# A change to a kernel

A Trainium2 kernel in Tile for eight cores. Each change is traced through the code before it is run; then its result is given, and at the end why.

## The inputs

From the reference program:

~~~python
D_MODEL = 1024
BATCH = 1
SEQ = 1024
DEPTH = 1
A_WIDTH = 256
A_GROUPS = 4
A_GDIM = A_WIDTH // A_GROUPS
CHUNK = 128
B_WIDTH = 256
POOL_WINDOWS = (2, 4, 8, 16)
B_GROUPS = len(POOL_WINDOWS)
B_GDIM = B_WIDTH // B_GROUPS
C_HEADS = 4
C_HEAD_DIM = 64
C_VDIM = 2 * C_HEAD_DIM
C_QK_WIDTH = C_HEADS * 2 * C_HEAD_DIM
C_V_WIDTH = C_HEADS * C_VDIM
Q_BLOCK = 128
N_BUCKETS = 32
MAX_EXACT = 16
MAX_DISTANCE = 128
IN_COLS = 2 * A_WIDTH + B_WIDTH + 2 * C_QK_WIDTH + C_V_WIDTH
N_BRANCH = 3
D_FF = 2816
CONV_WIDTH = 3
EPS = 1e-6
kernel_name = 'hybrid_gated_parallel_block'
_drawn_inputs = setup_float32
def setup_float32(seed: int = 0) -> dict:
    key = jax.random.key(0)
    ks = jax.random.split(key, 24)
    L, D = DEPTH, D_MODEL
    def nrm(k, shape, scale):
        return jax.random.normal(k, shape, jnp.float32) * scale
    def gain(k, shape):
        return 1.0 + nrm(k, shape, 0.05)
    return {
        'x': nrm(ks[0], (BATCH, SEQ, D), 1.0),
        'attn_norm_g': gain(ks[1], (L, D)),
        'w_in': nrm(ks[2], (L, D, IN_COLS), D ** -0.5),
        'w_gate': nrm(ks[3], (L, D, N_BRANCH * D), D ** -0.5),
        'b_gate': nrm(ks[4], (L, N_BRANCH * D), 0.01),
        'sgu_ln_g': gain(ks[5], (L, A_WIDTH)),
        'sgu_ln_b': nrm(ks[6], (L, A_WIDTH), 0.01),
        'sgu_w': nrm(ks[7], (L, A_GROUPS, CHUNK, CHUNK), CHUNK ** -0.5),
        'sgu_b': gain(ks[8], (L, A_GROUPS, CHUNK)),
        'proj_a': nrm(ks[9], (L, A_WIDTH, D), A_WIDTH ** -0.5),
        'pool_w': nrm(ks[10], (L, B_GROUPS, B_GDIM, B_GDIM), B_GDIM ** -0.5),
        'pool_scale': gain(ks[11], (L, B_WIDTH)),
        'proj_b': nrm(ks[12], (L, B_WIDTH, D), B_WIDTH ** -0.5),
        'diff_lam': nrm(ks[13], (L, 4, C_HEAD_DIM), 0.1),
        'diff_subln_g': gain(ks[14], (L, C_VDIM)),
        'proj_c': nrm(ks[15], (L, C_V_WIDTH, D), C_V_WIDTH ** -0.5),
        'w_out': nrm(ks[16], (L, D, D), D ** -0.5),
        'ffn_norm_g': gain(ks[17], (L, D)),
        'w_up': nrm(ks[18], (L, D, 2 * D_FF), D ** -0.5),
        'conv_w': nrm(ks[19], (L, CONV_WIDTH, D_FF), CONV_WIDTH ** -0.5),
        'conv_b': nrm(ks[20], (L, D_FF), 0.01),
        'w_down': nrm(ks[21], (L, D_FF, D), D_FF ** -0.5),
        'rel_bias': nrm(ks[22], (N_BUCKETS, C_HEADS), 0.5),
        'final_norm_g': gain(ks[23], (D,)),
    }
def setup_float32(seed=0):
    import zlib
    import numpy as np
    out = dict(_drawn_inputs(seed))
    spreads = {}
    factors = {'b_gate': 8.0,
     'sgu_ln_g': 4.987,
     'sgu_ln_b': 59.285,
     'sgu_b': 3.891,
     'pool_scale': 2.778,
     'diff_lam': 8.0,
     'diff_subln_g': 2.968,
     'conv_b': 24.651,
     'ffn_norm_g': 3.481}
    for name, (base, spread) in spreads.items():
        noise = np.random.default_rng([zlib.crc32(name.encode()), seed]).standard_normal(out[name].shape)
        drawn = base * np.exp(spread * noise) if base else spread * noise
        out[name] = jnp.asarray(drawn.astype(out[name].dtype))
    for name, factor in factors.items():
        out[name] = (out[name] * factor).astype(out[name].dtype)
    return out
def setup_inputs():
    return {k: jnp.asarray(v).astype(jnp.bfloat16) for k, v in setup_float32(0).items()}
~~~

## The kernel

This version passes the check below. Parts that the changes do not touch are left out, as marked.

~~~python
import math
import ml_dtypes
import numpy as np
import concourse.bass as bass
from concourse import mybir
from concourse.kernels.custom_comms.operand import DstId, remote_transfer
from concourse.libnrt import PhysicalAddress, logical_to_physical_core_id
from concourse.replica_groups import get_dma_mask_from_physical
BF = mybir.dt.bfloat16
F32 = mybir.dt.float32
ACT = mybir.ActivationFunctionType
ALU = mybir.AluOpType
AX = mybir.AxisListType
GROUP = [list(range(8))]
NBF = ml_dtypes.bfloat16
NEG = -1e30
def input_shard_spec():
    return {
        "rel_bias": (None, ("core_a", "core_b")),
        "w_down": (None, "hbm", None),
        "conv_w": (None, None, "hbm"),
        "conv_b": (None, "hbm"),
    }
def _bucket(r):
    n = max(r, 0)
    if n < 16:
        return n
    v = 16 + int(np.float32(np.log(np.float32(n) / np.float32(16))) / np.float32(math.log(8.0)) * np.float32(16))
    return min(v, 31)
def _consts():
    cb = np.zeros((128, 448), np.float32)
# ... lines 32 to 37 left out
    oh = np.zeros((2, 33, 512), np.float32)
    for j in range(2):
        for side in range(2):
            for b in range(2):
                delta = 0 if side == 0 else 64 * (2 * j - 1)
                for n in range(127):
                    r = 128 * (1 - b) + delta + 63 - n
                    col = (side * 2 + b) * 128 + n
                    if r < 0:
                        oh[j, 32, col] = 1.0
                    else:
                        oh[j, _bucket(r), col] += 1.0
                        oh[j, 31, col] -= 1.0
    pc = np.zeros((8, 128, 40), np.float32)
    wins = (2, 4, 8, 16)
    for c in range(8):
        for p in range(128):
            for blk in range(2):
                w = wins[2 * blk + p // 64]
                for t in range(16):
                    pc[c, p, blk * 16 + t] = w / min(t + 1, w) if c == 0 else 1.0
                pc[c, p, 37 + blk] = 1.0 / w
            pc[c, p, 32] = 0.0 if c == 0 else 1.0
            odd = c % 2 == 1
            pc[c, p, 33] = 1.0 if odd else 0.0
            pc[c, p, 34] = 1.0 if (not odd and c > 0) else 0.0
            pc[c, p, 35] = 1.0 if (odd and c > 1) else 0.0
            pc[c, p, 36] = 0.0 if odd else 1.0
            pc[c, p, 39] = 0.125
    return cb.astype(NBF), oh.astype(NBF), pc
def _peer(arm, r):
    return logical_to_physical_core_id(arm.logical - arm.logical % 8 + r, arm.node_id_4)
def _mask(arm, a, b):
    return get_dma_mask_from_physical(_peer(arm, a), _peer(arm, b))
def _bits(m):
    return bin(m).count("1")
def kernel(tc, ins, outs):
    nc = tc.nc
    out = outs[0]
    V, S, G, T = nc.vector, nc.scalar, nc.gpsimd, nc.tensor
    cb_np, oh_np, pc_np = _consts()
    cb_d = nc.inline_tensor(cb_np)
    oh_d = nc.inline_tensor(oh_np)
    pc_d = nc.inline_tensor(pc_np)
    pid = nc.partition_id()
    def send(cc, arm, r, dst_rank, src, dst):
        me = arm.logical % 8
        pa = PhysicalAddress.from_phys(_peer(arm, dst_rank))
        m = _mask(arm, me, dst_rank)
        return remote_transfer(dst_ids=[DstId(rid=pa.rid, pnc=pa.pnc)], dma_engine_mask=m, remote_sem=r.sem, src=src, dst=dst)
    def a2a(dst, src):
        with tc.collective(replica_groups=GROUP, shared_outs=[dst[:]], sems=1, alternate_barrier_sems=True) as cc:
            (r,) = cc.sems
            inc = cc.remote_dma_broadcast_einops(dst[:], src[:], remote_sem=r, rearrange="R p S f -> S p R f")
            cc.wait_inc(r, inc, acquire=[dst[:]])
    def pair(dst, src):
        with tc.collective(replica_groups=GROUP, shared_outs=[dst[:]], sems=1, alternate_barrier_sems=True) as cc:
            (r,) = cc.sems
            for arm in tc.SwitchCoreId([mybir.EngineType.Pool], n=128):
                me = arm.logical % 8
                cc.remote_dma_fused([send(cc, arm, r, me ^ 1, src[:], dst[:])])
                n = _bits(_mask(arm, me, me ^ 1))
            cc.wait_inc(r, n, acquire=[dst[:]])
    loads = []
    def after(i, *deps):
        for d in deps:
            tc.add_manual_dep(
                i.ins,
                d.ins.name,
                mybir.DependencyInfo(mybir.DependencyClass.Sync, mybir.DependencyReason.DATA),
                reason="load pacing",
            )
    def order(i, dep):
        tc.add_manual_dep(
            i.ins,
            dep.ins.name,
            mybir.DependencyInfo(mybir.DependencyClass.NoSync, mybir.DependencyReason.SCHED_ONLY),
            reason="queue order",
        )
    last_small = [None]
    def chained(dst, src, dep=None):
        i = nc.sync.dma_start(dst, src)
        if dep is not None:
            after(i, dep)
        if last_small[0] is not None:
            order(i, last_small[0])
        last_small[0] = i
    def load(dst, src, gate=2, dep=None):
        i = nc.sync.dma_start(dst, src)
        if dep is not None:
            after(i, dep)
        if len(loads) >= gate:
            after(i, loads[-gate])
        loads.append(i)
        return i
    with (
        tc.sbuf_pool(name="wt", bufs=1) as wt,
        tc.sbuf_pool(name="sb", bufs=1) as sb,
        tc.sbuf_pool(name="sb2", bufs=2) as sb2,
        tc.tile_pool(name="dr", bufs=1, space=bass.MemoryType.DRAM) as dr,
    ):
        x_sb = sb.tile([128, 1024], BF, name="x_sb")
        cb = sb.tile([128, 448], BF, name="cb")
        prA = sb.tile([8, 128], BF, name="prA")
        prB = sb.tile([72, 128], BF, name="prB")
        pc = sb.tile([128, 40], F32, name="pc")
        xs = sb.tile([128, 4, 1024], BF, name="xs")
        xv = ins["x"][0].rearrange("(m r j t) d -> r j t m d", r=2, j=2, t=64)
        for p in range(2):
            for r in range(2):
                nc.sync.dma_start(xs[64 * r : 64 * r + 64, 2 * p : 2 * p + 2, :], xv[r][bass.ds(pid % 2, 1), :, 2 * p : 2 * p + 2, :].rearrange("o t m d -> (o t) m d"))
        nc.sync.dma_start(x_sb[:], ins["x"][0, bass.ds(pid * 128, 128), :])
        nc.sync.dma_start(cb[:, 0:128], cb_d[:, 0:128])
        nc.scalar.dma_start(prA[:], ins["attn_norm_g"].rearrange("o (k p) -> (o k) p", p=128))
        ident = cb[:, 0:128]
        jmat = cb[0:64, 128:256]
        tri = cb[:, 256:384]
        e2 = cb[:, 384:448]
        mhalf = sb.tile([128, 8], F32, name="mhalf")
        warm = sb.tile([128, 1], F32, name="warm")
        ones = sb.tile([1, 128], BF, name="ones")
        V.memset(mhalf[:], -0.5)
        V.memset(warm[:], 1.0)
        V.memset(ones[:], 1.0)
        dummy = sb.tile([128, 512], BF, name="dummy")
        V.memset(dummy[:], 1.0)
        G.tensor_tensor(warm[:], warm[:], mhalf[:, 0:1], op=ALU.pow)
        warm2 = sb.tile([128, 1], F32, name="warm2")
        S.activation(warm2[:], mhalf[:, 0:1], ACT.Gelu)
        wabA = wt.tile([128, 8, 512], BF, name="wabA", tag="wab0")
        wabB = wt.tile([128, 8, 256], BF, name="wabB", tag="wab1")
        w_in = ins["w_in"][0].rearrange("(k p) n -> p k n", p=128)
        wqkv = wt.tile([128, 3, 8, 128], BF, name="wqkv")
        head = pid // 2
        def load_qkv(i, **kw):
            load(wqkv[:, i, :, :], w_in[:, :, bass.ds(head * 128 + (768 + 512 * i), 128)], **kw)
        sguw = sb.tile([128, 4, 128], BF, name="sguw")
        lng = sb.tile([128, 256], BF, name="lng")
        lnb = sb.tile([128, 256], BF, name="lnb")
        bs = sb.tile([1, 512], BF, name="bs")
        nc.gpsimd.dma_start(bs[:], ins["sgu_b"].rearrange("o g t -> o (g t)"))
        relb = sb.tile([33, 1], BF, name="relb")
        V.memset(relb[:], NEG)
        nc.gpsimd.dma_start(relb[0:32, :], ins["rel_bias"][:, :])
        oh = sb.tile([33, 512], BF, name="oh")
        nc.sync.dma_start(oh[:], oh_d[bass.ds(pid % 2, 1), :, :].rearrange("o p f -> (o p) f"))
        load_qkv(1)
        load_qkv(0)
        dl = sb.tile([128, 256], BF, name="dl")
        pwd = sb.tile([128, 2, 128], BF, name="pwd")
        V.memset(pwd[:], 0.0)
        pwv = ins["pool_w"][0].rearrange("(b g) c d -> g c b d", g=2)
        bgv = ins["b_gate"].rearrange("o (k p) -> (o k) p", p=128)
        rvd = dr.tile([1, 512], BF, name="rvd")
        rvs = sb.tile([1, 512], BF, name="rvs")
        hank = sb.tile([64, 4, 64], BF, name="hank")
        rvap = rvd[:]
        def load_mid(dep, dep1):
            for i in range(2):
                load(wabA[:, 4 * i : 4 * i + 4, :], w_in[:, 4 * i : 4 * i + 4, 0:512])
                order(loads[-1], loads[-2])
            load_qkv(2)
            order(loads[-1], loads[-2])
            order(nc.sync.dma_start(cb[:, 128:448], cb_d[:, 128:448]), loads[-1])
            order(nc.sync.dma_start(dl[:], ins["diff_lam"].rearrange("o a d -> o (a d)").partition_broadcast(128)), loads[-1])
            load(wabB[:], w_in[:, :, 512:768])
            order(loads[-1], loads[-2])
            last_small[0] = loads[-1]
        def load_small(dep):
            wgv = ins["w_gate"][0].rearrange("(k p) n -> p k n", p=128)
            load(wg[0][:], wgv[:, :, bass.ds(head * 256, 256)], dep=dep)
            order(loads[-1], last_small[0])
            last_small[0] = loads[-1]
            chained(sguw[:], ins["sgu_w"][0].rearrange("g t s -> t g s"))
            chained(lng[:], ins["sgu_ln_g"][0:1, :].partition_broadcast(128))
            chained(lnb[:], ins["sgu_ln_b"][0:1, :].partition_broadcast(128))
            for g in range(2):
                q = 64 * g
                chained(pwd[q : q + 64, :, q : q + 64], pwv[g])
            chained(pc[:], pc_d[bass.ds(pid, 1), :, :].rearrange("o p f -> (o p) f"))
        wg = [wt.tile([128, 8, 256], BF, name=f"wg{i}") for i in range(3)]
        pall = wt.tile([128, 8, 1024], BF, name="pall")
        pa, pb, pcw = pall[:, 0:2, :], pall[:, 2:4, :], pall[:, 4:8, :]
        wo = [wt.tile([128, 2, 1024], BF, name=f"wo{i}") for i in range(4)]
        fg = sb.tile([128, 1024], BF, name="fg")
        par = pid % 2
        fgroups = [(0, 2), (2, 2), (4, 2), (6, 2), (8, 3)]
        wup = [[None, None] for _ in fgroups]
# ... lines 226 to 228 left out
        def load_up(gi, half, dep=None):
            f0, nf = fgroups[gi]
            tag = {2: ("wg0", "wg1"), 3: ("wo0", "wo1"), 4: ("wab0", "wab1")}.get(gi, (f"wup{gi}_0", f"wup{gi}_1"))[half]
            w = wt.tile([128, 8, 128 * nf], BF, name=f"wup{gi}_{half}", tag=tag)
            load(w[:], wupv[:, :, bass.ds(par * 1408 + (2816 * half + 128 * f0), 128 * nf)], dep=dep)
            wup[gi][half] = w
        def load_down(gi, dep=None):
            f0, nf = fgroups[gi]
            wd = wt.tile([128, nf, 1024], BF, name=f"wdn{gi}", tag="wo2" if gi == 3 else f"wdn{gi}")
            load(wd[:], wdv[:, f0 : f0 + nf, :], dep=dep)
            wdn[gi] = wd
        def load_rest(dep, dep1):
            wgv = ins["w_gate"][0].rearrange("(k p) n -> p k n", p=128)
            for i in range(1, 3):
                load(wg[i][:], wgv[:, :, bass.ds(head * 256 + 1024 * i, 256)], dep=(None, dep1, None)[i])
                if i == 1:
                    order(loads[-1], last_small[0])
            load(pa, ins["proj_a"][0].rearrange("(k p) n -> p k n", p=128))
            load(pb, ins["proj_b"][0].rearrange("(k p) n -> p k n", p=128))
            pcv = ins["proj_c"][0].rearrange("(k p) n -> p k n", p=128)
            for i in range(2):
                load(pcw[:, 2 * i : 2 * i + 2, :], pcv[:, 2 * i : 2 * i + 2, :])
            wov = ins["w_out"][0].rearrange("(k p) n -> p k n", p=128)
            for i in range(4):
                load(wo[i][:], wov[:, 2 * i : 2 * i + 2, :])
            load_up(0, 0)
            load_up(0, 1)
        def rms(x_ap, rows, name, n_out, eps=1e-6):
            junk = sb.tile([128, 1024], BF, name="junk", tag="junk")
            ss = sb.tile([rows, 1], F32, name=f"ss_{name}")
            rr = sb.tile([rows, 1], F32, name=f"rr_{name}")
            S.activation(junk[0:rows, :], x_ap, ACT.Square, scale=1.0 / 32.0, accum_out=ss[:])
            G.tensor_scalar(ss[:], ss[:], eps, None, op0=ALU.add)
            G.tensor_tensor(rr[:], ss[:], mhalf[0:rows, 0:1], op=ALU.pow)
            return rr
        with (
            tc.sbuf_pool(name="ea", bufs=1) as ea,
            tc.psum_pool(name="psS", bufs=2) as psS,
            tc.psum_pool(name="psM", bufs=2) as psM,
            tc.psum_pool(name="psG", bufs=2) as psGt,
        ):
            def mt(shape, dt=F32):
                return psM.tile(shape, dt, name="m", tag="m")
            def gt(shape, dt=F32):
                return psGt.tile(shape, dt, name="g", tag="g")
            dps = gt([128, 512])
            for i in range(7):
                T.matmul(dps[:], lhsT=dummy[:, 0:128], rhs=dummy[:], start=True, stop=True)
            gps = mt([128, 8], BF)
            T.transpose(gps[:], prA[:], cb[0:8, 0:8])
            ag = sb.tile([128, 8], F32, name="ag")
            V.tensor_copy(ag[:], gps[:])
            dg = sb.tile([128, 5, 128], BF, name="dg")
            ss5 = sb.tile([128, 5], F32, name="ss5")
            r5 = sb.tile([128, 5], F32, name="r5")
            hraw = ea.tile([128, 8, 512], BF, name="hraw")
            hkt = ea.tile([128, 8, 512], BF, name="hkt")
            hT = sb.tile([128, 8, 128], BF, name="hT")
            def sqs(c, src, dep):
                junk = sb.tile([128, 1024], BF, name="junk", tag="junk")
                i = S.activation(junk[:], src, ACT.Square, scale=1.0 / 32.0, accum_out=ss5[:, c : c + 1])
                if dep is not None:
                    order(i, dep)
                return i
            def sqv(c, src, dep):
                junkv = sb.tile([128, 1024], BF, name="junkw", tag="junkw")
                i = V.scalar_tensor_tensor(junkv[:], src, 1.0 / 1024.0, src, op0=ALU.mult, op1=ALU.mult, accum_out=ss5[:, c : c + 1])
                order(i, dep)
                return i
            ls = sqs(0, xs[:, 0, :], None)
            lv = None
            for p in range(2):
                da = psS.tile([128, 4, 256], F32, name="sp", tag="sp")
                db = [(mt, gt)[p]([128, 2, 256]) for _ in range(2)]
                for k in range(8):
                    dst = da[:, k, :] if k < 4 else db[(k - 4) // 2][:, k % 2, :]
                    for m in range(2):
                        lt = T.matmul(dst[:, 128 * m : 128 * m + 128], lhsT=xs[:, 2 * p + m, 128 * k : 128 * k + 128], rhs=ident, start=True, stop=True)
                ts = slice(256 * p, 256 * p + 256)
                i = V.tensor_tensor(hraw[:, 0:4, ts], da[:], ag[:, 0:4].unsqueeze(2).broadcast_to([128, 4, 256]), op=ALU.mult)
                if lv is not None:
                    order(i, lv)
                lv = i
                for k in range(4, 8):
                    i = S.activation(hraw[:, k, ts], db[(k - 4) // 2][:, k % 2, :], ACT.Copy, scale=ag[:, k : k + 1])
                    order(i, ls)
                    ls = i
            cpa = ls
            lv = sqv(2, xs[:, 2, :], sqv(1, xs[:, 1, :], lv))
            ls = sqs(4, x_sb[:], sqs(3, xs[:, 3, :], ls))
            V.tensor_scalar(r5[:], ss5[:], 1e-6, None, op0=ALU.add)
            rpow = G.tensor_tensor(r5[:], r5[:], mhalf[:, 0:5], op=ALU.pow)
            for m in range(5):
                V.tensor_scalar(dg[:, m, :], ident, r5[:, m : m + 1], None, op0=ALU.mult)
            kp = mt([128, 512])
            qp = mt([128, 512])
            last = lt
            for dst, w in ((kp, 1), (qp, 0)):
                for k in range(8):
                    if w == 0 and k == 6:
                        rbp = gt([128, 512])
                        for m in range(4):
                            rbm = T.matmul(rbp[:, 128 * m : 128 * m + 128], lhsT=dummy[:, 0:128], rhs=dg[:, m, :], start=True, stop=True)
                            if m == 0:
                                order(rbm, last)
                        oa = psS.tile([128, 8, 128], F32, name="sp", tag="sp")
                        ob_ = gt([128, 3, 128])
                        for kk_ in range(8):
                            d_ = oa[:, kk_, :] if kk_ < 5 else ob_[:, kk_ - 5, :]
                            last = T.matmul(d_, lhsT=x_sb[:, 128 * kk_ : 128 * kk_ + 128], rhs=dg[:, 4, :], start=True, stop=True)
                            if kk_ == 0:
                                order(last, rbm)
                    qlast = T.matmul(dst[:], lhsT=wqkv[:, w, k, :], rhs=hraw[:, k, :], start=k == 0, stop=k == 7)
                    order(qlast, last)
                    last = qlast
            rb = sb.tile([128, 512], BF, name="rb")
            S.activation(rb[:], rbp[:], ACT.Copy)
            V.tensor_tensor(hT[:, 0:5, :], oa[:, 0:5, :], ag[:, 0:5].unsqueeze(2).broadcast_to([128, 5, 128]), op=ALU.mult)
            for k in range(5, 8):
                S.activation(hT[:, k, :], ob_[:, k - 5, :], ACT.Copy, scale=ag[:, k : k + 1])
            for br in range(3):
                order(S.dma_start(prB[8 + 2 * br : 10 + 2 * br, :], ins["b_gate"].rearrange("o (k p) -> (o k) p", p=128)[bass.ds(head * 2 + 8 * br, 2), :]), cpa)
            order(G.dma_start(prB[14:16, :], ins["pool_scale"].rearrange("o (k p) -> (o k) p", p=128)), rpow)
            order(G.dma_start(prB[0:8, :], ins["ffn_norm_g"].rearrange("o (k p) -> (o k) p", p=128)), rpow)
            order(G.dma_start(prB[16:17, :], ins["diff_subln_g"][:, :]), rpow)
            order(G.dma_start(prB[17:50, :], ins["conv_w"].rearrange("o w (f p) -> (o w f) p", p=128)), rpow)
            order(G.dma_start(prB[50:61, :], ins["conv_b"].rearrange("o (f p) -> (o f) p", p=128)), rpow)
            load_mid(None, None)
            def wabk(k, a, b):
                return wabA[:, k, a:b] if b <= 512 else wabB[:, k, a - 512 : b - 512]
            uvp = psS.tile([128, 2, 512], F32, name="sp", tag="sp")
            up = uvp[:, 0, 0:256].rearrange("p (b t) -> p b t", b=2)
            for b in range(2):
                for k in range(8):
                    order(T.matmul(up[:, b, :], lhsT=wabk(k, 128 * b, 128 * b + 128), rhs=hT[:, k, :], start=k == 0, stop=k == 7), qlast)
            uT = ea.tile([128, 2, 128], BF, name="uT")
            S.activation(uT[:], up, ACT.Gelu)
            vp = uvp[:, 1, 0:256]
            for k in range(8):
                last = T.matmul(vp, lhsT=hT[:, k, :], rhs=wabk(k, 256, 512), start=k == 0, stop=k == 7)
            rvp = gt([1, 512])
            rvm = T.matmul(rvp[:], lhsT=relb[:], rhs=oh[:], start=True, stop=True)
            S.activation(rvs[:], rvp[:], ACT.Copy)
            chained(rvd[:], rvs[:])
            chained(hank[:], bass.AP(tensor=rvap.tensor, offset=rvap.offset, ap=[[1, 64], [128, 4], [1, 64]]))
            vg = ea.tile([128, 256], F32, name="vg")
            gelu1 = S.activation(vg[:], vp, ACT.Gelu)
            zb = ea.tile([128, 2, 144], F32, name="zb")
            zl = ea.tile([128, 2, 16], F32, name="zl")
            zr = ea.tile([128, 2, 16], F32, name="zr")
            V.memset(zr[:], 0.0)
            kk = ea.tile([128, 512], BF, name="kk")
            kp2 = ea.tile([128, 512], BF, name="kp2")
            kv = ea.tile([128, 512], BF, name="kv")
            vp2 = ea.tile([128, 512], BF, name="vp2")
            kev = V.tensor_tensor(kk[:], kp[:], rb[:], op=ALU.mult)
            load_small(kev)
            qbd = ea.tile([128, 8, 128], BF, name="qbd")
            G.memset(qbd[0:64, :, 64:128], 0.0)
            G.memset(qbd[64:128, :, 0:64], 0.0)
            for h in range(2):
                hs = slice(64 * h, 64 * h + 64)
                qd = V.scalar_tensor_tensor(qbd[hs, :, hs], qp[hs, :].rearrange("p (b t) -> p b t", b=8), 0.125, rb[hs, :].rearrange("p (b t) -> p b t", b=8), op0=ALU.mult, op1=ALU.mult)
            hd = qd
            for q in range(4):
                hs = slice(2 * q, 2 * q + 2)
                hd0, hd = hd, V.tensor_tensor(hkt[:, hs, :], hraw[:, hs, :], rb[:].unsqueeze(1).broadcast_to([128, 2, 512]), op=ALU.mult)
                order(hd, hd0)
            vvp = gt([128, 4, 128])
            for m in range(4):
                for k in range(8):
                    vm = T.matmul(vvp[:, m, :], lhsT=hraw[:, k, 128 * m : 128 * m + 128], rhs=wqkv[:, 2, k, :], start=k == 0, stop=k == 7)
                    if m == k == 0:
                        order(vm, last)
            zp = mt([128, 2, 128])
            for b in range(2):
                for k in range(8):
                    T.matmul(zp[:, b, :], lhsT=wabk(k, 512 + 128 * b, 640 + 128 * b), rhs=hT[:, k, :], start=k == 0, stop=k == 7)
            S.activation(zb[:, :, 16:144], zp[:], ACT.Copy)
            V.tensor_copy(zl[:], zb[:, :, 128:144])
            vev = V.tensor_tensor(kv[:].rearrange("p (m d) -> p m d", m=4), vvp[:], r5[:, 0:4].unsqueeze(2).broadcast_to([128, 4, 128]), op=ALU.mult)
            order(vev, hd)
            with tc.collective(replica_groups=GROUP, shared_outs=[kp2[:], vp2[:], zr[:]], sems=2, alternate_barrier_sems=True) as cc:
                rk, rv = cc.sems
                for arm in tc.SwitchCoreId([mybir.EngineType.Pool], n=128):
# ... lines 414 to 416 left out
                    cc.wait_inc(rk, n, acquire=[kp2[:]])
                    cc.remote_dma_fused([send(cc, arm, rv, me ^ 1, kv[:], vp2[:])])
                    if me < 7:
                        cc.remote_dma_fused([send(cc, arm, rv, me + 1, zl[:], zr[:])])
                    if me > 0:
                        n += _bits(_mask(arm, me - 1, me))
                    cc.wait_inc(rv, n, acquire=[vp2[:], zr[:]])
            pps = gt([128, 61], BF)
            after(T.transpose(pps[:], prB[0:61, :], cb[0:61, 0:61]), qlast)
            pT = sb.tile([128, 61], F32, name="pT")
            V.tensor_copy(pT[:], pps[:])
            fgn, bgt, psc = pT[:, 0:8], pT[:, 8:14], pT[:, 14:16]
            cw, cbias = pT[:, 17:50], pT[:, 50:61]
            hbg = sb.tile([128, 6], F32, name="hbg")
            V.tensor_scalar(hbg[:], bgt, 0.5, None, op0=ALU.mult)
            sg = sb.tile([128, 1], F32, name="sg")
            V.tensor_scalar(sg[:], pT[:, 16:17], 0.8, None, op0=ALU.mult)
            load_rest(kev, vev)
            dlv = dl[:].rearrange("p (a b d) -> p a b d", a=2, b=2)
            lpr = sb.tile([128, 2, 64], F32, name="lpr")
            order(V.tensor_tensor(lpr[:], dlv[:, :, 0, :], dlv[:, :, 1, :], op=ALU.mult), kev)
            lsum = sb.tile([128, 2], F32, name="lsum")
            V.tensor_reduce(lsum[:], lpr[:], axis=AX.X, op=ALU.add)
            lexp = sb.tile([128, 2], F32, name="lexp")
            after(S.activation(lexp[:], lsum[:], ACT.Exp), gelu1)
            cvec = sb.tile([128, 1], F32, name="cvec")
            V.memset(cvec[:], 1.0)
            V.tensor_scalar(cvec[64:128, :], lexp[64:128, 1:2], lexp[64:128, 0:1], 0.2, op0=ALU.subtract, op1=ALU.subtract)
            ysend = ea.tile([128, 8, 64], BF, name="ysend")
            yc = ea.tile([128, 8, 64], BF, name="yc")
            ss8 = sb.tile([128, 4], F32, name="ss8")
            r8 = sb.tile([128, 4], F32, name="r8")
            ks, vs = (kk, kp2), (kv, vp2)
            gsab = ea.tile([128, 8, 256], BF, name="gsab", tag="hsend0")
            gsc = ea.tile([128, 8, 128], BF, name="gsc")
            tgab = ea.tile([128, 8, 256], BF, name="tgab", tag="hall0")
            tgcc = ea.tile([128, 8, 128], BF, name="tgcc")
            tgc = ea.tile([128, 3, 8, 128], BF, name="tgc")
# ... lines 455 to 457 left out
            def gates(i):
                br, b = divmod(i, 2)
                gp = gt([128, 512])
                for k in range(8):
                    gm = T.matmul(gp[:], lhsT=wg[br][:, k, 128 * b : 128 * b + 128], rhs=hkt[:, k, :], start=k == 0, stop=k == 7)
                    if i == 5:
                        if k == 5:
                            order(gm, last_av[0])
                        g5.append(gm)
                dst = gsab[:, :, 64 * i : 64 * i + 64] if br < 2 else gsc[:, :, 64 * b : 64 * b + 64]
                last_tanh[0] = S.activation(dst, gp[:].rearrange("p (s t) -> p s t", s=8), ACT.Tanh, bias=hbg[:, i : i + 1], scale=0.5)
            us_ = [None, None]
            yss = []
            def unpack(src, br, off, copy):
                for b in range(2):
                    o = tgc[:, br].rearrange("p (h b) (j t) -> p b h j t", b=2, j=2)[:, b]
                    u = us_[b] = copy(o, src[:, :, off + 64 * b : off + 64 * b + 64].rearrange("p (h j) t -> p h j t", j=2))
                return u
            acc = ea.tile([128, 8, 128], BF, name="acc")
            mg = ea.tile([128, 8, 128], BF, name="mg", tag="qbd")
            last_pr = [None]
            def project(pp, q, w, y, nk, dep=None):
                for b in range(4):
                    blk = 4 * q + b
                    for k in range(nk):
                        mm = T.matmul(pp[:, b, :], lhsT=w[:, k, 128 * blk : 128 * blk + 128], rhs=y(k), start=k == 0, stop=k == nk - 1)
                        if dep is not None and b == 0 and k == 0:
                            after(mm, dep)
                        if b == k == 0 and last_pr[0] is not None:
                            order(mm, last_pr[0])
                last_pr[0] = mm
                return pp
            def gated_ab(q):
                qs = slice(4 * q, 4 * q + 4)
                for br, w, y in ((0, pa, yaT), (1, pb, ybT)):
                    pp = pab[q][br]
                    if br == 0:
                        order(V.scalar_tensor_tensor(acc[:, qs], tgc[:, 0, qs], 1.0, pp, op0=ALU.add, op1=ALU.mult), yss[2])
                    else:
                        tmp = sb2.tile([128, 4, 128], BF, name="gtmp")
                        order(V.scalar_tensor_tensor(tmp[:], tgc[:, 1, qs], 1.0, pp, op0=ALU.add, op1=ALU.mult), yss[2])
                        G.tensor_tensor(acc[:, qs], acc[:, qs], tmp[:], op=ALU.add)
            reds, Ps, aTs = {}, {}, {}
            osb = ea.tile([128, 4, 128], F32, name="osb")
            def att_a(i):
                n = 64 * (i + 1)
                sp = psS.tile([128, 2, 512], F32, name="sp", tag="sp")
                for side in range(2):
                    T.matmul(sp[:, side, 0:n], lhsT=qbd[:, i, :], rhs=ks[side][:, 0:n], start=True, stop=False)
                    if i == 0:
                        T.matmul(sp[:, side, 0:64], lhsT=jmat, rhs=hank[:, 2 * side + 1, :], start=False, stop=True)
                    else:
                        T.matmul(sp[:, side, n - 128 : n], lhsT=jmat, rhs=hank[:, 2 * side : 2 * side + 2, :], start=False, stop=True)
                nm = sb2.tile([128, 1], F32, name="nm", bufs=3)
                reds[i] = V.tensor_reduce(nm[:], sp[:, :, 0:n], axis=AX.XY, op=ALU.max, negate=True)
                P = sb2.tile([128, 2, 512], BF, name="P", bufs=3)
                if i % 2 == 0:
                    V.memset(P[:, :, n : n + 64], 0.0)
                rs = sb2.tile([128, 1], F32, name="rs", bufs=3)
                last_exp[0] = S.activation(P[:, :, 0:n], sp[:, :, 0:n], ACT.Exp, bias=nm[:, 0:1], accum_out=rs[:])
                ri = sb2.tile([128, 1], F32, name="ri", bufs=3)
                V.reciprocal(ri[:], rs[:])
                C = sb2.tile([128, 64], BF, name="C", bufs=3)
                V.tensor_scalar(C[:], e2, ri[:, 0:1], cvec[:, 0:1], op0=ALU.mult, op1=ALU.mult)
                Ps[i] = (P, C)
            def att_b(i):
                P, C = Ps[i]
                m_n = (i + 2) // 2
                at = mt([128, 8, 64])
                for side in range(2):
                    for m in range(m_n):
                        T.matmul(at[:, side * m_n + m, :], lhsT=P[:, side, 128 * m : 128 * m + 128], rhs=C[:], start=True, stop=True)
                if i % 2 == 1:
                    aTs[i // 2] = sb2.tile([128, 8, 2, 64], BF, name="aT", bufs=2)
                last_at[0] = V.tensor_copy(aTs[i // 2][:, 0 : 2 * m_n, i % 2, :], at[:, 0 : 2 * m_n, :])
            def out_pair(j, aT, src):
                ob = mt([128, 128])
                nk = 2 * (j + 1)
                avs = []
                for idx in range(nk):
                    side, m = divmod(idx, j + 1)
                    last_av[0] = T.matmul(ob[:], lhsT=src(aT, idx), rhs=vs[side][:, 128 * m : 128 * m + 128], start=idx == 0, stop=idx == nk - 1)
                    avs.append(last_av[0])
                junk = sb2.tile([128, 128], BF, name="junk2")
                last_sq[0] = S.activation(junk[:], ob[:], ACT.Square, scale=1.0 / math.sqrt(128.0), accum_out=ss8[:, j : j + 1])
                S.activation(osb[:, j, :], ob[:], ACT.Copy)
                return avs[0]
            def att_c(j):
                return out_pair(j, aTs[j], lambda t, idx: t[:, idx, :, :].rearrange("p b t -> p (b t)"))
            def finish(lo, hi):
# ... lines 548 to 551 left out
                on = sb2.tile([128, 2, 128], BF, name="on")
# ... lines 553 to 563 left out
            st = sb.tile([128, 6], F32, name="st")
            mv = sb.tile([128, 2], F32, name="mv")
            after(V.bn_stats(st[:], vg[:]), reds[6])
            V.bn_aggr(mv[:], st[:])
            vr = sb.tile([128, 1], F32, name="vr")
# ... lines 569 to 572 left out
            vn = ea.tile([128, 256], BF, name="vn")
# ... lines 574 to 577 left out
            wsT = sb.tile([128, 4, 128], BF, name="wsT")
# ... lines 579 to 583 left out
            yaT = sb.tile([128, 2, 128], BF, name="yaT")
# ... lines 585 to 599 left out
            s2 = ea.tile([128, 2, 144], F32, name="s2")
            s4 = ea.tile([128, 2, 144], F32, name="s4")
            s8 = ea.tile([128, 144], F32, name="s8")
            s16 = ea.tile([128, 144], F32, name="s16")
# ... lines 604 to 607 left out
            pTm = ea.tile([128, 2, 128], BF, name="pTm")
# ... lines 609 to 617 left out
            at10s = psS.tile([128, 2, 512], F32, name="sp", tag="sp")
            at10 = at10s[:, 0, 0:256].rearrange("p (s b t) -> p s b t", s=2, b=2)
            for i in range(2):
                P, C = Ps[i]
                for side in range(2):
                    T.matmul(at10[:, side, i, :], lhsT=P[:, side, 0:128], rhs=C[:], start=True, stop=True)
            aT10 = sb2.tile([128, 8, 2, 64], BF, name="aT", bufs=2)
# ... lines 625 to 648 left out
            ybps = psS.tile([128, 2, 512], F32, name="sp", tag="sp")
            ybp = ybps[:, 0, 0:256].rearrange("p (b t) -> p b t", b=2)
            ybT = sb.tile([128, 2, 128], BF, name="ybT")
# ... lines 652 to 660 left out
            q1 = psS.tile([128, 2, 512], F32, name="sp", tag="sp")
# ... lines 662 to 670 left out
            trs = psS.tile([128, 2, 512], F32, name="sp", tag="sp")
            xo0 = psS.tile([128, 2, 512], F32, name="sp", tag="sp")
            xo = [xo0[:, 0, :], gt([128, 256])[:], gt([128, 256])[:]]
            xcols = ((0, 512), (512, 768), (768, 1024))
            def w_out(n, k):
                T.matmul(xo[n], lhsT=mg[:, k, :], rhs=wo[k // 2][:, k % 2, xcols[n][0] : xcols[n][1]], start=k == 0, stop=k == 7)
            pps2 = [project(mt([128, 4, 128]), q, pcw, lambda k: yc[:, 2 * k : 2 * k + 2, :], 4) for q in range(2)]
            for q in range(2):
                pp = pps2[q]
                gated_ab(q)
                for e in range(2):
                    k0 = 4 * q + 2 * e
                    tmp = sb2.tile([128, 2, 128], BF, name="gtmp2")
# ... lines 684 to 702 left out
            ssf = sb.tile([128, 2], F32, name="ssf")
            ssv = sb.tile([128, 1], F32, name="ssv")
            r2 = sb.tile([128, 1], F32, name="r2")
            x1b = sb.tile([128, 1024], BF, name="x1b")
            dg2 = sb.tile([128, 128], BF, name="dg2")
            hO = sb.tile([128, 8, 128], BF, name="hO")
            hP = sb.tile([128, 8, 128], BF, name="hP")
            def square(n):
                sl = slice(512 * n, 512 * n + 512)
                junk = sb.tile([128, 1024], BF, name="junk", tag="junk")
                return S.activation(junk[:, sl], x1b[:, sl], ACT.Square, scale=1.0 / 32.0, accum_out=ssf[:, n : n + 1])
# ... lines 714 to 728 left out
            hl = sb.tile([128, 8, 2], BF, name="hl")
            hlc = V.tensor_copy(hl[:], hO[:, :, 126:128])
            order(square(1), eva)
            junkv = sb.tile([128, 512], BF, name="junkv")
# ... lines 733 to 739 left out
            rec = sb.tile([128, 8, 2], BF, name="rec")
            V.memset(rec[:], 0.0)
            ro = sb.tile([128, 128], BF, name="ro")
            rp = sb.tile([128, 128], BF, name="rp")
            rrec = sb.tile([128, 2], BF, name="rrec")
# ... lines 745 to 759 left out
        with tc.tile_pool(name="la", bufs=1, reuse_waits="tile") as la:
            gu = la.tile([128, 11, 2, 128], BF, name="gu")
            with (
                tc.tile_pool(name="psA", bufs=8, space=bass.MemoryType.PSUM, reuse_waits="tile") as psA,
            ):
                dacc = {}
                def down(f, blk, n):
                    gi = min(f // 2, 4)
                    return T.matmul(dacc[blk][n][:], lhsT=gu[:, f, blk, :], rhs=wdn[gi][:, f - 2 * gi, 512 * n : 512 * n + 512], start=f == 0, stop=f == 10)
                NOWN = 4
                BANKS = ((0, 1), (2, 3), (4, 5), (6, 7))
                def own_first(f, gp, uq, hook=False):
                    gi = min(f // 2, 4)
                    fs = slice(128 * (f - 2 * gi), 128 * (f - 2 * gi) + 128)
                    for k in range(8):
                        og = T.matmul(gp[:, 132:260], lhsT=wup[gi][0][:, k, fs], rhs=hO[:, k, :], start=k == 0, stop=k == 7)
                    if hook:
                        order(T.matmul(fbt[7][:, 256:384], lhsT=dummy[:, 0:128], rhs=dg2[:], start=True, stop=True), og)
                    for k in range(8):
                        last = T.matmul(uq[:, 1, :], lhsT=wup[gi][1][:, k, fs], rhs=hO[:, k, :], start=k == 0, stop=k == 7)
                    return last
                for f in range(11):
                    gi = min(f // 2, 4)
                    fo = 128 * (f - 2 * gi)
                    if f == 0:
                        fbt = [psA.tile([128, 512], F32, name="fb", tag="b") for _ in range(8)]
# ... lines 786 to 795 left out
                        hx = la.tile([128, 8, 260], BF, name="hx")
# ... lines 797 to 806 left out
                        th = la.tile([128, 2, 8, 2], BF, name="th")
# ... lines 808 to 811 left out
                        r2x = la.tile([128, 260], BF, name="r2x")
                        V.tensor_copy(r2x[:, 132:260], ro[:])
                        V.tensor_copy(r2x[:, 2:130], rp[:])
                        tr_ = la.tile([128, 2, 2], BF, name="tr_")
# ... lines 816 to 822 left out
                    else:
                        if f == NOWN:
                            dacc[0] = [psA.tile([128, 512], F32, name=f"da1{n}", tag="b") for n in range(2)]
                        gp = psA.tile([128, 512], F32, name="gp", tag="b")
                        uq = psA.tile([128, 2, 128], F32, name="uq", tag="b")
# ... lines 828 to 839 left out
                    gs = la.tile([128, 260], F32, name="gs", bufs=2)
                    V.tensor_tensor(gs[:], gp[:, 0:260], r2x[:], op=ALU.mult)
                    gv = gs[:].rearrange("p (b t) -> p b t", b=2)
                    cv = la.tile([128, 2, 128], F32, name="cv", bufs=2)
# ... lines 844 to 846 left out
                    ge = la.tile([128, 2, 128], F32, name="ge", bufs=2)
# ... lines 848 to 851 left out
                    else:
                        us = la.tile([128, 2, 128], F32, name="us", bufs=2)
# ... lines 854 to 861 left out
                part = la.tile([128, 1024], BF, name="part")
                prec = la.tile([128, 1024], BF, name="prec")
# ... lines 864 to 866 left out
                y = la.tile([128, 1024], F32, name="y")
                xp = la.tile([128, 1024], F32, name="xp")
                ssz = la.tile([128, 1], F32, name="ssz")
                ssz1 = la.tile([128, 1], F32, name="ssz1")
                ssz2 = la.tile([128, 1], F32, name="ssz2")
                r3 = la.tile([128, 1], F32, name="r3")
# ... lines 873 to 875 left out
                for i, (c0, c1) in enumerate(cols):
                    da = psA.tile([128, c1 - c0], F32, name=f"dq{i}", tag="b")
# ... lines 878 to 889 left out
                    junk = sb.tile([128, 1024], BF, name="junk", tag="junk")
                    if i < 2:
                        S.activation(junk[:, sl], y[:, sl], ACT.Square, scale=1.0 / 32.0, accum_out=(ssz, ssz1)[i][:])
                    else:
                        junk2 = la.tile([128, 128], BF, name="junk2")
                        V.scalar_tensor_tensor(junk2[:], y[:, sl], 1.0 / 1024.0, y[:, sl], op0=ALU.mult, op1=ALU.mult, accum_out=ssz2[:])
                V.tensor_scalar(r3[:], ssz[:, 0:1], ssz2[:, 0:1], 1e-6, op0=ALU.add, op1=ALU.add)
                yf = la.tile([128, 512], F32, name="yf")
# ... lines 898 to 900 left out
            yo = la.tile([128, 1024], BF, name="yo")
# ... lines 902 to 909 left out
            gat = wt.tile([128, 8, 1024], BF, name="gat", tag="pall")
# ... lines 911 to 928 left out
~~~

## The check

Each version is built for the chip and then run in the instruction-level simulator with its race detector on. The run must end, and the outputs must be finite and agree with the reference within bounds. A version can fail by a data race, a semaphore race, a deadlock, NaN or inf, wrong values, a read of memory that it has not written, or a refusal by the build. The simulator fills memory that was never written with NaN and refuses most reads of bytes that still belong to an earlier tile. Tile gives a tile its slot at its first write; tiles of one tag take their slots in the order in which the code first writes them, while other ready work may be reordered; a deadlock over slots is found when the kernel is built.

## Change 1, to the kernel above

~~~diff
--- before.py
+++ after.py
@@ -141,13 +141,20 @@
         prA = sb.tile([8, 128], BF, name="prA")
         prB = sb.tile([72, 128], BF, name="prB")
         pc = sb.tile([128, 40], F32, name="pc")
+        w_in = ins["w_in"][0].rearrange("(k p) n -> p k n", p=128)
+        wabA = wt.tile([128, 8, 512], BF, name="wabA", tag="wab0")
+        wabB = wt.tile([128, 8, 256], BF, name="wabB", tag="wab1")
+        chained(cb[:, 0:128], cb_d[:, 0:128])
+        chained(wabA[:, 0:4, :], w_in[:, 0:4, 0:512])
         xs = sb.tile([128, 4, 1024], BF, name="xs")
         xv = ins["x"][0].rearrange("(m r j t) d -> r j t m d", r=2, j=2, t=64)
         for p in range(2):
             for r in range(2):
-                nc.sync.dma_start(xs[64 * r : 64 * r + 64, 2 * p : 2 * p + 2, :], xv[r][bass.ds(pid % 2, 1), :, 2 * p : 2 * p + 2, :].rearrange("o t m d -> (o t) m d"))
-        nc.sync.dma_start(x_sb[:], ins["x"][0, bass.ds(pid * 128, 128), :])
-        nc.sync.dma_start(cb[:, 0:128], cb_d[:, 0:128])
+                chained(xs[64 * r : 64 * r + 64, 2 * p : 2 * p + 2, :], xv[r][bass.ds(pid % 2, 1), :, 2 * p : 2 * p + 2, :].rearrange("o t m d -> (o t) m d"))
+        wqkv = wt.tile([128, 3, 8, 128], BF, name="wqkv")
+        head = pid // 2
+        chained(wqkv[:, 1], w_in[:, :, bass.ds(head * 128 + 1280, 128)])
+        chained(x_sb[:], ins["x"][0, bass.ds(pid * 128, 128), :])
         nc.scalar.dma_start(prA[:], ins["attn_norm_g"].rearrange("o (k p) -> (o k) p", p=128))
         ident = cb[:, 0:128]
         jmat = cb[0:64, 128:256]
@@ -164,11 +171,6 @@
         G.tensor_tensor(warm[:], warm[:], mhalf[:, 0:1], op=ALU.pow)
         warm2 = sb.tile([128, 1], F32, name="warm2")
         S.activation(warm2[:], mhalf[:, 0:1], ACT.Gelu)
-        wabA = wt.tile([128, 8, 512], BF, name="wabA", tag="wab0")
-        wabB = wt.tile([128, 8, 256], BF, name="wabB", tag="wab1")
-        w_in = ins["w_in"][0].rearrange("(k p) n -> p k n", p=128)
-        wqkv = wt.tile([128, 3, 8, 128], BF, name="wqkv")
-        head = pid // 2
         def load_qkv(i, **kw):
             load(wqkv[:, i, :, :], w_in[:, :, bass.ds(head * 128 + (768 + 512 * i), 128)], **kw)
         sguw = sb.tile([128, 4, 128], BF, name="sguw")
@@ -180,9 +182,9 @@
         V.memset(relb[:], NEG)
         nc.gpsimd.dma_start(relb[0:32, :], ins["rel_bias"][:, :])
         oh = sb.tile([33, 512], BF, name="oh")
-        nc.sync.dma_start(oh[:], oh_d[bass.ds(pid % 2, 1), :, :].rearrange("o p f -> (o p) f"))
-        load_qkv(1)
         load_qkv(0)
+        order(loads[-1], last_small[0])
+        order(nc.sync.dma_start(oh[:], oh_d[bass.ds(pid % 2, 1), :, :].rearrange("o p f -> (o p) f")), loads[-1])
         dl = sb.tile([128, 256], BF, name="dl")
         pwd = sb.tile([128, 2, 128], BF, name="pwd")
         V.memset(pwd[:], 0.0)
@@ -193,10 +195,9 @@
         hank = sb.tile([64, 4, 64], BF, name="hank")
         rvap = rvd[:]
         def load_mid(dep, dep1):
-            for i in range(2):
-                load(wabA[:, 4 * i : 4 * i + 4, :], w_in[:, 4 * i : 4 * i + 4, 0:512])
-                order(loads[-1], loads[-2])
             load_qkv(2)
+            order(loads[-1], loads[-2])
+            load(wabA[:, 4:8, :], w_in[:, 4:8, 0:512])
             order(loads[-1], loads[-2])
             order(nc.sync.dma_start(cb[:, 128:448], cb_d[:, 128:448]), loads[-1])
             order(nc.sync.dma_start(dl[:], ins["diff_lam"].rearrange("o a d -> o (a d)").partition_broadcast(128)), loads[-1])
@@ -314,33 +315,41 @@
                     order(i, ls)
                     ls = i
             cpa = ls
-            lv = sqv(2, xs[:, 2, :], sqv(1, xs[:, 1, :], lv))
-            ls = sqs(4, x_sb[:], sqs(3, xs[:, 3, :], ls))
-            V.tensor_scalar(r5[:], ss5[:], 1e-6, None, op0=ALU.add)
-            rpow = G.tensor_tensor(r5[:], r5[:], mhalf[:, 0:5], op=ALU.pow)
-            for m in range(5):
-                V.tensor_scalar(dg[:, m, :], ident, r5[:, m : m + 1], None, op0=ALU.mult)
+            lv = sqv(3, xs[:, 3, :], sqv(1, xs[:, 1, :], lv))
+            ls = sqs(4, x_sb[:], sqs(2, xs[:, 2, :], ls))
+            for c0, c1 in ((0, 3), (3, 5)):
+                V.tensor_scalar(r5[:, c0:c1], ss5[:, c0:c1], 1e-6, None, op0=ALU.add)
+                rpow = G.tensor_tensor(r5[:, c0:c1], r5[:, c0:c1], mhalf[:, 0 : c1 - c0], op=ALU.pow)
+                for m in range(c0, c1):
+                    V.tensor_scalar(dg[:, m, :], ident, r5[:, m : m + 1], None, op0=ALU.mult)
             kp = mt([128, 512])
             qp = mt([128, 512])
             last = lt
             for dst, w in ((kp, 1), (qp, 0)):
                 for k in range(8):
-                    if w == 0 and k == 6:
-                        rbp = gt([128, 512])
-                        for m in range(4):
-                            rbm = T.matmul(rbp[:, 128 * m : 128 * m + 128], lhsT=dummy[:, 0:128], rhs=dg[:, m, :], start=True, stop=True)
-                            if m == 0:
-                                order(rbm, last)
-                        oa = psS.tile([128, 8, 128], F32, name="sp", tag="sp")
-                        ob_ = gt([128, 3, 128])
-                        for kk_ in range(8):
-                            d_ = oa[:, kk_, :] if kk_ < 5 else ob_[:, kk_ - 5, :]
-                            last = T.matmul(d_, lhsT=x_sb[:, 128 * kk_ : 128 * kk_ + 128], rhs=dg[:, 4, :], start=True, stop=True)
-                            if kk_ == 0:
-                                order(last, rbm)
                     qlast = T.matmul(dst[:], lhsT=wqkv[:, w, k, :], rhs=hraw[:, k, :], start=k == 0, stop=k == 7)
                     order(qlast, last)
                     last = qlast
+            vvp = gt([128, 4, 128])
+            oa = psS.tile([128, 8, 128], F32, name="sp", tag="sp")
+            ob_ = gt([128, 3, 128])
+            rbp = psS.tile([128, 512], F32, name="sp", tag="sp")
+            for m in range(4):
+                for k in range(8):
+                    vm = T.matmul(vvp[:, m, :], lhsT=hraw[:, k, 128 * m : 128 * m + 128], rhs=wqkv[:, 2, k, :], start=k == 0, stop=k == 7)
+                    if k == 0:
+                        order(vm, last)
+                last = vm
+                if m == 2:
+                    for b in range(4):
+                        rbm = T.matmul(rbp[:, 128 * b : 128 * b + 128], lhsT=dummy[:, 0:128], rhs=dg[:, b, :], start=True, stop=True)
+                        order(rbm, last)
+                    for k in range(8):
+                        om = T.matmul(oa[:, k, :] if k < 5 else ob_[:, k - 5, :], lhsT=x_sb[:, 128 * k : 128 * k + 128], rhs=dg[:, 4, :], start=True, stop=True)
+                        if k == 0:
+                            order(om, rbm)
+                    last = om
+            qlast = last
             rb = sb.tile([128, 512], BF, name="rb")
             S.activation(rb[:], rbp[:], ACT.Copy)
             V.tensor_tensor(hT[:, 0:5, :], oa[:, 0:5, :], ag[:, 0:5].unsqueeze(2).broadcast_to([128, 5, 128]), op=ALU.mult)
@@ -356,14 +365,13 @@
             load_mid(None, None)
             def wabk(k, a, b):
                 return wabA[:, k, a:b] if b <= 512 else wabB[:, k, a - 512 : b - 512]
-            uvp = psS.tile([128, 2, 512], F32, name="sp", tag="sp")
-            up = uvp[:, 0, 0:256].rearrange("p (b t) -> p b t", b=2)
+            up = psS.tile([128, 2, 512], F32, name="sp", tag="sp")[:, 0, 0:256].rearrange("p (b t) -> p b t", b=2)
             for b in range(2):
                 for k in range(8):
                     order(T.matmul(up[:, b, :], lhsT=wabk(k, 128 * b, 128 * b + 128), rhs=hT[:, k, :], start=k == 0, stop=k == 7), qlast)
             uT = ea.tile([128, 2, 128], BF, name="uT")
             S.activation(uT[:], up, ACT.Gelu)
-            vp = uvp[:, 1, 0:256]
+            vp = psS.tile([128, 2, 512], F32, name="sp", tag="sp")[:, 0, 0:256]
             for k in range(8):
                 last = T.matmul(vp, lhsT=hT[:, k, :], rhs=wabk(k, 256, 512), start=k == 0, stop=k == 7)
             rvp = gt([1, 512])
@@ -394,20 +402,14 @@
                 hs = slice(2 * q, 2 * q + 2)
                 hd0, hd = hd, V.tensor_tensor(hkt[:, hs, :], hraw[:, hs, :], rb[:].unsqueeze(1).broadcast_to([128, 2, 512]), op=ALU.mult)
                 order(hd, hd0)
-            vvp = gt([128, 4, 128])
-            for m in range(4):
-                for k in range(8):
-                    vm = T.matmul(vvp[:, m, :], lhsT=hraw[:, k, 128 * m : 128 * m + 128], rhs=wqkv[:, 2, k, :], start=k == 0, stop=k == 7)
-                    if m == k == 0:
-                        order(vm, last)
             zp = mt([128, 2, 128])
             for b in range(2):
                 for k in range(8):
                     T.matmul(zp[:, b, :], lhsT=wabk(k, 512 + 128 * b, 640 + 128 * b), rhs=hT[:, k, :], start=k == 0, stop=k == 7)
             S.activation(zb[:, :, 16:144], zp[:], ACT.Copy)
             V.tensor_copy(zl[:], zb[:, :, 128:144])
-            vev = V.tensor_tensor(kv[:].rearrange("p (m d) -> p m d", m=4), vvp[:], r5[:, 0:4].unsqueeze(2).broadcast_to([128, 4, 128]), op=ALU.mult)
-            order(vev, hd)
+            for m in range(4):
+                vev = S.activation(kv[:, 128 * m : 128 * m + 128], vvp[:, m, :], ACT.Copy, scale=r5[:, m : m + 1])
             with tc.collective(replica_groups=GROUP, shared_outs=[kp2[:], vp2[:], zr[:]], sems=2, alternate_barrier_sems=True) as cc:
                 rk, rv = cc.sems
                 for arm in tc.SwitchCoreId([mybir.EngineType.Pool], n=128):
~~~

### Trace

1. The hunks, in order.
   - Hunk 1 (141): declares `w_in`, `wabA`, `wabB`, `wqkv` and `head` earlier. It puts `cb[:, 0:128]`, `wabA[:, 0:4, :]`, four `xs` pieces, `wqkv[:, 1]` and `x_sb` on the sync queue through `chained`.
   - Hunk 2 (164): deletes the old declarations.
   - Hunk 3 (180): drops `load_qkv(1)`, keeps `load_qkv(0)`, and orders it and the `oh` load.
   - Hunk 4 (193): in `load_mid`, `load_qkv(2)` comes first, then `wabA[:, 4:8, :]`.
   - Hunk 5 (314): swaps the squares of columns 2 and 3, splits `r5` into columns 0:3 and 3:5, and moves the `vvp` matmuls up with `rbp`, `oa` and `ob_` between them. `rbp` moves to tag "sp".
   - Hunk 6 (356): `up` and `vp` become two "sp" tiles.
   - Hunk 7 (394): removes the old `vvp` block. `kv` is now written by four ScalarE copies scaled by `r5`.

2. Early loads.
   - `chained` and `order` are defined above, and `pid` exists. For `wqkv[:, 1]` the column offset is head*128 + 1280, and the old `load_qkv(1)` gives 768 + 512 = 1280. Shapes are [128, 8, 128] on both sides.
   - `wabA[:, 0:4, :]` takes `w_in[:, 0:4, 0:512]`, which is the old i = 0 piece. The remaining 4:8 is loaded in `load_mid`. Both halves precede the `up` matmuls in the code.
   - Can `last_small[0]` be None at `order(loads[-1], last_small[0])`? No, because eight `chained` calls have run and the last is `x_sb`.

3. Pacing in `load_mid`.
   - On entry `loads` holds one item, `load_qkv(0)`. `load_qkv(2)` sees length 1 < 2, so it gets no gate, and `order(loads[-1], loads[-2])` names item 0.
   - The `wabA` load sees length 2 and is gated on item 0. `wabB` sees length 3 and is gated on `load_qkv(2)`. Every edge points backward, so indices and edges hold.

4. Squares and `r5`.
   - Column 0 comes from `sqs`, 1 and 3 from `sqv`, 2 and 4 from `sqs`.
   - First trip (0, 3): `ss5[:, 0:3]` has all three writers above it, and `mhalf[:, 0:3]` matches in width. Last trip (3, 5): two columns against `mhalf[:, 0:2]`.
   - `dg[:, m, :]` is written for m = 0..4. The `rbp` matmuls read b = 0..3 and `oa` reads 4, all later in the code. GpSimd touches SBUF only, and its operands are F32 SBUF tiles. This place is sound.

5. Who writes the operands of the moved `vvp` matmuls before they read them?
   - The instruction is `T.matmul(vvp[:, m, :], lhsT=hraw[:, k, 128 * m : 128 * m + 128], rhs=wqkv[:, 2, k, :], ...)`.
   - `hraw`: both p trips fill columns 0:256 and 256:512 for k = 0..7, above. Written.
   - `wqkv[:, 1]`: the chained load. `wqkv[:, 0]`: `load_qkv(0)`. `wqkv[:, 2]`: the only printed writer is `load_qkv(2)`, inside `load_mid`.
   - Where is `load_mid` called? `load_mid(None, None)` stands as a context line at the head of hunk 6, after the `prB` DMAs, which follow `rb` and `hT`. The new `vvp` loop stands before `rb`.
   - First trip m = 0, k = 0 reads `wqkv[:, 2, 0, :]` with no DMA to it traced yet. Middle trip m = 2, k = 3 reads `wqkv[:, 2, 3, :]`, still none. Last trip m = 3, k = 7 is the same. All 32 matmuls read unwritten bytes.

6. Could scheduling put the DMA first anyway?
   - Dependencies come from access history in code order. A read traced before the write gives a write-after-read edge, so the load waits for the matmuls. It cannot be turned into the producer.
   - `load_mid` was only reordered inside its body, and its call did not move. In the old code the `vvp` loop stood after that call, which is why the read was good there.
   - Do left-out lines supply a writer? The printed code between the declaration of `wqkv` and this loop is complete except for lines 226 to 228, beside `load_up`, where `wupv`, `wdv` and `wdn` must be set. Nothing printed suggests a `wqkv` load there.
   - Has the tile a slot? Yes, its first write is `wqkv[:, 1]`, so the read lands in allocated but never written bytes. In the simulator those are NaN.

7. Does a deadlock at build come before that? Slots by tag:
   - "g": `dps`, two `db` of p = 1, `vvp`, `ob_`, `rvp`, `pps`. With 2 slots, `vvp` and `ob_` take those freed by the `hraw` copies. `rvp` takes the slot of `ob_`, freed by the `hT` copies. `pps` then needs `vvp` or `rvp` freed, and both have readers above it.
   - "sp": `da` twice, then `rbp` and `oa` by first write, then `up` and `vp`. `rbp` is freed by `rb`'s copy and `oa` by the `hT` product. No later tile is needed for either.
   - "m": `kp`, `qp`, then `zp`, which needs `kp` freed by `kev`.
   - The delayed `load_qkv(2)` waits on the `vvp` matmuls, which need `hraw`, `dg` and `x_sb` via the order chain, and it is ordered behind `load_qkv(0)`. None of these comes after `load_mid`. No cycle.

8. PSUM rules.
   - `vvp` holds four groups in one bank. The Trainium skill's PSUM page says a start clears the bank's written bits, not its data. Each group ends at k = 7 before the next starts, enforced by `order(vm, last)`, and the groups use disjoint columns.
   - The interleaved `rbp` and `oa` matmuls go to other tiles and therefore other banks.
   - `oa` is 8 × 128 × 4 = 4096 bytes, the size of an "sp" slot.

9. The new `kv` copies: ScalarE reads F32 PSUM, takes a [128, 1] F32 SBUF scale and writes BF16 SBUF. This is legal. `vev` becomes the last of the four, and `load_rest(kev, vev)` uses it as `dep1` for `wg[1]`, a backward edge. The removed `order(vev, hd)` was only scheduling.

10. Consequence of step 5. If that read were let through, the NaN weights would make `vvp` NaN, then `kv`, then `vp2` on the pair core, and the attention output. The read of never-written SBUF comes earlier than any of these, so it ranks first. It is certain on every schedule and every core, since nothing in it depends on timing. NaN further on would be the next consequence. No build refusal or slot cycle was found ahead of it. The forecast is a failure on the read of `wqkv[:, 2]` before its load.

Verdict before the run: it reads memory that it has not written, or goes out of bounds (chance of passing: 3 in 100).

### Result

The version read memory that it had not written, or went out of bounds.

~~~text
concourse.bass_interp.WorkerFailure: Worker process crashed during simulation: 1 (exit code 1), 2 (exit code 1), 3 (exit code 1), 4 (exit code 1), 5 (exit code 1), 6 (exit code 1), 7 (exit code 1), 8 (exit code 1)
Worker 1 raised RuntimeError: Attempt to read data for sbuf tensor wqkv_129 (id: 14) accessed memory that's uninitialized
(The other workers' errors are in this exception's `raised`, and on stderr.)
~~~

## Trying a fix

Step 5 found this: the message's tensor `wqkv_129` is `wqkv`, and the uninitialized part is `wqkv[:, 2]`, read by the moved `vvp` matmuls. Moving the `load_mid(None, None)` call above their loop supplies the missing writer and preserves its internal load order.

~~~diff
--- before.py
+++ after.py
@@ -331,4 +331,5 @@
                     order(qlast, last)
                     last = qlast
+            load_mid(None, None)
             vvp = gt([128, 4, 128])
             oa = psS.tile([128, 8, 128], F32, name="sp", tag="sp")
@@ -363,5 +364,4 @@
             order(G.dma_start(prB[17:50, :], ins["conv_w"].rearrange("o w (f p) -> (o w f) p", p=128)), rpow)
             order(G.dma_start(prB[50:61, :], ins["conv_b"].rearrange("o (f p) -> (o f) p", p=128)), rpow)
-            load_mid(None, None)
             def wabk(k, a, b):
                 return wabA[:, k, a:b] if b <= 512 else wabB[:, k, a - 512 : b - 512]
~~~

The load of `wqkv[:, 2]` now precedes all 32 `vvp` matmuls in the code, so they wait for it. The moved loads wait only on earlier loads, and no tile is added. The remaining risk is a hidden fault among the new slots: `rvp` must take the slot of `ob_` while `vvp` stays live until the `kv` copies, and `up` and `vp` follow `rbp` and `oa`. No cycle shows there, so a pass is likely. Chance of passing: 88 in 100.

The patched version passed the check.

The run confirms the moved call: `wqkv[:, 2]` now has its load above the 32 matmuls, which cures the fault. The patched version was not run on a chip. Nothing of the change is given up, and the check calls for no other mending. The forecast's "`rvp` must take the slot of `ob_`" is too strong: the `kv` copies need only `vvp` and `r5`, so the slot of `vvp` may also come free first.

## Why change 1 failed

The deciding rule is that Tile derives dependencies from access history in traced order. A read traced first makes the later DMA wait for it, and that DMA never supplies the data of the read. Before the change, the whole `vvp` loop stood after the call of `load_mid`, and that protected it.

A chip would be harmed too (not run): the matmuls would multiply whatever bytes SBUF held, and `kv` would be wrong.

The trace in hindsight. Side remarks in steps 6, 7 and 8 are too strong. Step 7 gives `rvp` the slot of `ob_` and `zp` that of `kp`, but no edge forces either: `rvp` may take the slot of `vvp`, and `zp` that of `qp`, which the two writes of `qbd` from `qp` free. Step 6 says that `load_mid` was only reordered inside its body, while it also lost the `wabA[:, 0:4, :]` load to hunk 1. Step 8 says that `order(vm, last)` makes each `vvp` group end before the next starts. For m = 3, `last` is the `om` of k = 7, and only the `om` of k = 0 has an edge behind `rbm`, so this chain of edges does not tie group 3 to the end of group 2. The patched version keeps the loop and passed, so no harm showed. Step 5 decided it, by asking where `load_mid` is called; step 6 rightly ruled out rescue by reordering. Recounted and correct: 768 + 512 = 1280, eight `chained` calls, 32 matmuls, 4096 bytes for `oa`, and the gates of step 3.

Step 6 partly guessed that left-out lines 226 to 228 hold no load of that slice; the message, which names the tensor but no slice, bears this out together with the pass after moving only the `load_mid` call. Since the run reached simulation, step 7's finding of no slot cycle holds for the build. The patched version's pass also supports steps 2, 3, 4 and 9, and step 8 apart from the remark on `order(vm, last)`, as far as the check goes. Step 10's NaN chain was not run. No second fault showed.

To carry over. When a change moves matmuls earlier past a helper that issues loads, check for each operand slice that its load is traced above the new position. A write to another slice of the same tile does not cover it.
